# A change to a kernel

A Trainium2 kernel in Tile. Each change is traced through the code before it is run; then its result is given, and at the end why.

## The inputs

From the reference program:

~~~python
D_MODEL = 1024
BATCH = 1
SEQ = 2048
DEPTH = 1
DEC_BATCH = 8
DEC_SEQ = 16
PAST_LEN = 256
CHUNK = 64
WINDOW = 128
N_WIN_CHUNKS = WINDOW // CHUNK
ATTN_WIDTH = D_MODEL // 2
N_HEADS = 8
HEAD_DIM = ATTN_WIDTH // N_HEADS
N_KV_HEADS = 2
GQA_GROUP = N_HEADS // N_KV_HEADS
Q_DIM = N_HEADS * HEAD_DIM
KV_DIM = N_KV_HEADS * HEAD_DIM
POOL_WIDTH = D_MODEL - ATTN_WIDTH
POOL_WINDOWS = (2, 4, 8, 16)
N_POOL_GROUPS = len(POOL_WINDOWS)
POOL_GROUP_DIM = POOL_WIDTH // N_POOL_GROUPS
POOL_HIST = max(POOL_WINDOWS) - 1
IN_PROJ_DIM = Q_DIM + 2 * KV_DIM + POOL_WIDTH
D_FF = 4 * D_MODEL
PLE_DIM = 256
RMS_EPS = 1e-6
kernel_name = "hymba_swa_sink_pool_stream_step"
_drawn_inputs = setup_inputs
def setup_inputs(seed: int = 0) -> dict:
    key = jax.random.key(seed)
    ks = jax.random.split(key, 24)
    f32 = jnp.float32
    def nrm(k, shape, scale=1.0):
        return jax.random.normal(k, shape, f32) * scale
    def gain(k, shape):
        return 1.0 + 0.05 * jax.random.normal(k, shape, f32)
    return {
        "x_prompt": nrm(ks[0], (BATCH, SEQ, D_MODEL)),
        "x_sample": nrm(ks[1], (DEC_BATCH, DEC_SEQ, D_MODEL)),
        "cache_k": nrm(ks[2], (DEPTH, DEC_BATCH, WINDOW, N_KV_HEADS, HEAD_DIM)),
        "cache_v": nrm(ks[3], (DEPTH, DEC_BATCH, WINDOW, N_KV_HEADS, HEAD_DIM)),
        "state_pool": nrm(ks[4], (DEPTH, DEC_BATCH, POOL_HIST, POOL_WIDTH)),
        "p_prompt": nrm(ks[5], (DEPTH, BATCH, SEQ, PLE_DIM)),
        "p_sample": nrm(ks[6], (DEPTH, DEC_BATCH, DEC_SEQ, PLE_DIM)),
        "ln_mix": gain(ks[7], (DEPTH, D_MODEL)),
        "w_in": nrm(ks[8], (DEPTH, D_MODEL, IN_PROJ_DIM), D_MODEL ** -0.5),
        "attn_sinks": nrm(ks[9], (DEPTH, N_HEADS), 0.5),
        "g_attn_out": gain(ks[10], (DEPTH, ATTN_WIDTH)),
        "w_pool": nrm(ks[11], (DEPTH, N_POOL_GROUPS, POOL_GROUP_DIM, POOL_GROUP_DIM), POOL_GROUP_DIM ** -0.5),
        "pool_scale": 0.5 + 0.05 * jax.random.normal(ks[12], (DEPTH, POOL_WIDTH), f32),
        "g_pool_out": gain(ks[13], (DEPTH, POOL_WIDTH)),
        "w_out": nrm(ks[14], (DEPTH, D_MODEL, D_MODEL), D_MODEL ** -0.5),
        "ln_ffn": gain(ks[15], (DEPTH, D_MODEL)),
        "w_up": nrm(ks[16], (DEPTH, D_MODEL, D_FF), D_MODEL ** -0.5),
        "w_down": nrm(ks[17], (DEPTH, D_FF, D_MODEL), D_FF ** -0.5),
        "ln_ple": gain(ks[18], (DEPTH, D_MODEL)),
        "w_ple_gate": nrm(ks[19], (DEPTH, D_MODEL, D_MODEL), D_MODEL ** -0.5),
        "w_ple_proj": nrm(ks[20], (DEPTH, PLE_DIM, D_MODEL), PLE_DIM ** -0.5),
        "ln_final": gain(ks[21], (D_MODEL,)),
    }
def setup_inputs(seed=0):
    import zlib
    import numpy as np
    out = dict(_drawn_inputs(seed))
    spreads = {}
    factors = {'attn_sinks': 8.0, 'ln_ple': 25.7}
    for name, (base, spread) in spreads.items():
        noise = np.random.default_rng([zlib.crc32(name.encode()), seed]).standard_normal(out[name].shape)
        drawn = base * np.exp(spread * noise) if base else spread * noise
        out[name] = __import__('jax').numpy.asarray(drawn.astype(out[name].dtype))
    for name, factor in factors.items():
        out[name] = (out[name] * factor).astype(out[name].dtype)
    return out
~~~

## The kernel

This version passes the check below. Parts that the changes do not touch are left out, as marked.

~~~python
from contextlib import ExitStack
import concourse.bass as bass
import concourse.tile as tile
from concourse import mybir
from concourse._compat import with_exitstack
F32 = mybir.dt.float32
F32R = mybir.dt.float32r
I32 = mybir.dt.int32
AF = mybir.ActivationFunctionType
ALU = mybir.AluOpType
AX = mybir.AxisListType
PSUM = bass.MemoryType.PSUM
DRAM = bass.MemoryType.DRAM
P = 128
D = 1024
KT = D // P
SEQ = 2048
NSTREAM = 8
TDEC = 16
NSAMP = NSTREAM * TDEC
NTOK = SEQ + NSAMP
BLOCKS = [256, 384, 384, 384, 384, 384]
STARTS = [sum(BLOCKS[:i]) for i in range(len(BLOCKS))]
SEQ_A = "I0 P1 M0 A0 K0 S0 I1 P2 M1 K1 I2 R0 A1 O0 P3 F0 R1 M2 K2 I3 A2 O1 R2 M3 F1 P4 K3 O2 A3 F2 P5 R3 I4 M4 O3 A4 F3 K4 I5 R4 M5 K5 A5 O4 F4 R5"
NXR = 4
TAGS = ("ms ms ms ms ms").split()
LOENG = [lambda nc: nc.vector]
ADENG = [lambda nc: nc.gpsimd]
QLENG = lambda nc: nc.vector
NQ1, NQ2 = 12, 13
NWR, NWL, NWH = 6, 5, 5
ROWS = {"xr": NXR, "sqa": 5, "sqt": 2, "rt": 2, "ot": 2}
NPR = [128] + BLOCKS[1:]
TILE0 = [sum(NPR[:i]) // P for i in range(len(NPR))]
CUTS = [256, 620, 984, 1348, 1712, 2072, 2432]
HALVES = []
for t0, t1 in zip(CUTS, CUTS[1:]):
    HALVES.append([])
    while t0 < t1:
        u = t0 % NTOK
        b = max(i for i in range(len(BLOCKS)) if STARTS[i] <= u)
        e = min(t1 - t0, STARTS[b] + BLOCKS[b] - u)
        HALVES[-1].append((b, u - STARTS[b], u - STARTS[b] + e))
        t0 += e
HN = [sum(c1 - c0 for _, c0, c1 in h) for h in HALVES]
HSTART = [sum(HN[:i]) for i in range(len(HN))]
HMAX = max(HN)
OPS = ("B11", "T2", "B21", "T1", "T3", "B22", "T4")
WOPS = ("A11", "S2", "A12", "S1", "S3", "S4", "A22")
NMAX = max(BLOCKS)
NQT = 4
NG = 4
HIST = 15
POOL_W = (2, 4, 8, 16)
WINDOW = 128
FT = 32
FCH = 4
NCH = FT // FCH
NPAIR = FT // 2
EPS = 1e-6
NEG = -1.0e30
NKEY = WINDOW + TDEC
C_GMIX, C_GFFN, C_GPLE, C_GFIN, C_GOUT = 0, 8, 16, 24, 32
C_PSC = 40
C_SINK = 44
C_SINKC = 52
C_W = 53
@with_exitstack
def hymba_step(ctx: ExitStack, tc: tile.TileContext, ins, outs):
    nc = tc.nc
    (xT, pT, ckT, cv, spT, w_in, w_out, w_up, w_down, w_gate, w_ple, w_pool, cvec, cshape) = ins
    (yT, k_out, v_out, pool_p_out, pool_s_out) = outs
    def xblk(t, k, b):
        o = STARTS[b] * k * P
        return t[o : o + P * k * BLOCKS[b]].rearrange("(p k n) -> p k n", p=P, k=k)
    const = ctx.enter_context(tc.tile_pool(name="const", bufs=1))
    wp = ctx.enter_context(tc.tile_pool(name="wp", bufs=3))
    quads = ctx.enter_context(tc.tile_pool(name="quads", bufs=NQ1))
    tmp = ctx.enter_context(tc.tile_pool(name="tmp", bufs=3))
    dram = ctx.enter_context(tc.tile_pool(name="dram", bufs=1, space=DRAM))
    pst = ctx.enter_context(tc.tile_pool(name="pst", bufs=2, space=PSUM))
    nc.scalar.preload_act_table_set("natural_log_exp_and_others")
    cv_sb = const.tile([P, C_W], F32, name="cv_sb")
    nc.sync.dma_start(out=cv_sb, in_=cvec)
    ones = const.tile([P, P], F32, name="ones")
    eps_t = const.tile([P, 1], F32, name="eps_t")
    nc.vector.memset(ones, 1.0)
    nc.vector.memset(eps_t, EPS)
    def half(t, k, h):
        o = HSTART[h] * k * P
        return t[o : o + P * k * HN[h]].rearrange("(p k n) -> p k n", p=P, k=k)
    rsd = [dram.tile([P, n], F32, name=f"rsd{b}") for b, n in enumerate(BLOCKS)]
    x1d = [dram.tile([P, KT, n], F32, name=f"x1d{b}") for b, n in enumerate(BLOCKS)]
    PS_BUFS = {"mm": 2, "sc": 2, "tr": 2, "pv": 1, "ms": 1}
    def ps_tile(tag, nm):
        return pst.tile([P, 512], F32, tag=tag, name=nm, bufs=PS_BUFS[tag])
    cnt = [0]
    dn_ring = [0]
    def ps_dn(nm):
        dn_ring[0] += 1
        return ps_tile(("mm", "mm", "pv")[dn_ring[0] % 3], nm)
    class WU:
        def __init__(self, units):
            self.units = units
        def hi(self, k):
            return self.units[k // 4][0][:, k % 4, :]
        def lo(self, k):
            return self.units[k // 4][1][:, k % 4, :]
    def load_u(src, eng=None):
        raw = wp.tile([P, 4, P], F32, tag="wr", name="wraw", bufs=NWR)
        nc.sync.dma_start(out=raw, in_=src)
        cnt[0] += 1
        return split_u(raw, eng or (nc.vector if cnt[0] % 2 else nc.gpsimd))
    def split_u(raw, eng):
        hi = wp.tile([P, 4, P], F32R, tag="wh", name="whi", bufs=NWH)
        lo = wp.tile([P, 4, P], F32R, tag="wl", name="wlo", bufs=NWL)
        split(raw, hi, lo, eng)
        return hi, lo
    def load_w(src, ktiles):
        return WU([load_u(src[:, k : k + 4, :]) for k in range(0, ktiles, 4)])
    def mm3(ps, whl, xs, first=True, last=True):
        n = len(xs)
        for i, (wk, (xh, xl)) in enumerate(xs):
            nc.tensor.matmul(ps, lhsT=whl.hi(wk), rhs=xh, start=first and i == 0, stop=False)
            nc.tensor.matmul(ps, lhsT=whl.lo(wk), rhs=xh, start=False, stop=False)
            nc.tensor.matmul(ps, lhsT=whl.hi(wk), rhs=xl, start=False, stop=last and i == n - 1)
    def ks(xt, N, kk):
        return [(k, (at8(xt[0], k)[:, :N], at8(xt[1], k)[:, :N])) for k in kk]
    def at8(qs, k):
        return qs[k // 4][:, k % 4, :]
    def split(src, hi, lo, lo_eng):
        nc.scalar.copy(out=hi, in_=src)
        lo_eng.tensor_tensor(out=lo, in0=src, in1=hi.bitcast(F32), op=ALU.subtract)
    class SumSq:
        def __init__(self, n, acc=None):
            self.n = n
            self.acc = acc if acc is not None else tmp.tile([P, NMAX], F32, tag="sqa", name="sqa", bufs=5)
            self.first = True
            self.last_sig = None
        def add(self, ap, c0=0, eng=nc.gpsimd, t=None):
            n = ap.shape[-1]
            o = self.acc[:, c0 : c0 + n]
            if self.first:
                self.last = nc.scalar.activation(out=o, in_=ap, func=AF.Square)
                self.first = False
            else:
                t = (t if t is not None else tmp.tile([P, NMAX], F32, tag="sqt", name="sqt", bufs=2))[:, :n]
                self.last = nc.scalar.activation(out=t, in_=ap, func=AF.Square)
                eng.tensor_tensor(out=o, in0=o, in1=t, op=ALU.add)
        def rstd_dve(self, dim, pstile):
# ... lines 151 to 153 left out
            y, u = (tmp.tile([P, NMAX], F32, tag="rt", name="rs_t", bufs=2)[:, :n] for _ in range(2))
            v = self.acc[:, :n]
            V = nc.vector
# ... lines 157 to 167 left out
        def rstd_load(self, dim, pstile):
            last = self.last_sig if self.last_sig is not None else self.last
            with tc.issue_after(last.ins if hasattr(last, "ins") else last):
                nc.scalar.preload_act_table_set("natural_log_exp_and_others")
            return self.rstd(dim, pstile)
        def rstd(self, dim, pstile):
            n = self.n
            ps = pstile[:, :n]
            nc.tensor.matmul(ps, lhsT=ones, rhs=self.acc[:, :n], start=True, stop=True)
            return self.rstd_ps(dim, ps)
        def rstd_ps(self, dim, ps):
            n = self.n
            u = self.acc[:, :n]
            y = tmp.tile([P, NMAX], F32, tag="rt", name="rs_t", bufs=2)[:, :n]
            nc.scalar.activation(out=u, in_=ps, func=AF.Ln, scale=1.0 / dim, bias=eps_t)
            nc.scalar.activation(out=y, in_=u, func=AF.Exp, scale=-0.5)
            nc.vector.scalar_tensor_tensor(out=u, in0=ps, scalar=EPS * dim, in1=y, op0=ALU.add, op1=ALU.mult)
            nc.vector.scalar_tensor_tensor(out=u, in0=u, scalar=-0.5 / dim, in1=y, op0=ALU.mult, op1=ALU.mult)
            nc.vector.scalar_tensor_tensor(out=u, in0=u, scalar=1.5, in1=y, op0=ALU.add, op1=ALU.mult)
            return u
    def gain_split(src, g, hi, lo, eng):
        c = cv_sb[:, g : g + 1]
        nc.scalar.activation(out=hi, in_=src, func=AF.Copy, scale=c)
        eng.scalar_tensor_tensor(out=lo, in0=src, scalar=c, in1=hi.bitcast(F32), op0=ALU.mult, op1=ALU.subtract)
    def row_tile(nm):
        return tmp.tile([P, NMAX], F32, tag="xr", name=nm, bufs=NXR)
    def load_norm(b, src, g, hl, rstd):
        N = BLOCKS[b]
        sq = SumSq(N)
        for k in range(KT):
            x = row_tile("x")[:, :N]
            nc.sync.dma_start(out=x, in_=src[:, k, :])
            gain_split(x, g + k, at8(hl[0], k)[:, :N], at8(hl[1], k)[:, :N], LOENG[k % len(LOENG)](nc))
            sq.add(x, eng=ADENG[k % len(ADENG)](nc))
        return rstd(sq)
    def hl_tile(nm):
        return tuple(
            [quads.tile([P, 4, NMAX], F32R, tag="q4", name=nm + c, bufs=NQ1) for _ in range(2)] for c in "hl"
        )
    state = {}
    nb = len(BLOCKS)
    def out_rstd(b):
        st_b = state[b]
        st_b["rb"] = st_b["sqb"].rstd(512, ps_tile(TAGS[3], "ps_ms"))
        st_b["ra"] = st_b["sqa"].rstd(512, ps_tile(TAGS[3], "ps_ms"))
    def out_proj(b, fill=()):
        N = BLOCKS[b]
        st_b = state[b]
        if "rb" not in st_b:
            out_rstd(b)
        rb, ra = st_b["rb"], st_b["ra"]
        sq = st_b["sq1"] = SumSq(N)
        for d in range(KT):
            whl = load_w(w_out[d], KT)
            xr = row_tile("xr")[:, :N]
            nc.sync.dma_start(out=xr, in_=xblk(xT, KT, b)[:, d, :])
            pb_ = ps_tile("mm", "ps_ob")[:, :N]
            mm3(pb_, whl, ks(st_b["mx"], N, range(4, 8)))
            pa_ = ps_tile("mm", "ps_oa")[:, :N]
            mm3(pa_, whl, ks(st_b["mx"], N, range(0, 4)))
            t = tmp.tile([P, NMAX], F32, tag="ot", name="ot", bufs=2)[:, :N]
            nc.vector.tensor_tensor(out=t, in0=pb_, in1=rb, op=ALU.mult)
            nc.gpsimd.tensor_tensor(out=xr, in0=xr, in1=t, op=ALU.add)
            t = tmp.tile([P, NMAX], F32, tag="ot", name="ot", bufs=2)[:, :N]
            nc.vector.tensor_tensor(out=t, in0=pa_, in1=ra, op=ALU.mult)
            nc.vector.tensor_tensor(out=xr, in0=xr, in1=t, op=ALU.add)
            nc.sync.dma_start(out=x1d[b][:, d, :], in_=xr)
            sq.add(xr, eng=nc.gpsimd)
            if d % 2 and fill:
                fill.pop(0)()
    def out_fin(b):
        rs = state[b]["sq1"].rstd(D, ps_tile("ms", "ps_ms"))
        nc.sync.dma_start(out=rsd[b], in_=rs)
    with tc.tile_pool(name="pa", bufs=2) as pa:
        mask = pa.tile([P, 256], F32, name="mask", bufs=1)
        ident = pa.tile([P, P], F32, name="ident", bufs=1)
        invc = pa.tile([P, NG, 16], F32, name="invc", bufs=1)
        pgain = pa.tile([P, NG], F32, name="pgain", bufs=1)
        nsink = pa.tile([P, 9], F32, name="nsink", bufs=1)
        wpool_h = pa.tile([P, NG, P], F32R, name="wpool_h", bufs=1)
        wpool_l = pa.tile([P, NG, P], F32R, name="wpool_l", bufs=1)
        NVP = 7
        vph = [pa.tile([P, 192], F32R, name=f"vph{i}", bufs=1) for i in range(NVP)]
        vpl = [pa.tile([P, 192], F32R, name=f"vpl{i}", bufs=1) for i in range(NVP)]
        ext = pa.tile([P, NG, HIST + NMAX], F32, name="ext", bufs=1)
        smp_v = pa.tile([P, NSAMP], F32, name="smp_v", bufs=1)
        def consts():
            nc.sync.dma_start(out=mask, in_=cshape[:, 0:256])
            nc.sync.dma_start(out=ident, in_=cshape[:, 256:384])
            nc.sync.dma_start(out=invc, in_=cshape[:, 384:448].rearrange("p (g j) -> p g j", g=NG))
            wpool_raw = pa.tile([P, NG, P], F32, tag="at", name="wpool_raw", bufs=3)
            nc.sync.dma_start(out=wpool_raw, in_=w_pool)
            split(wpool_raw, wpool_h, wpool_l, nc.gpsimd)
            nc.vector.tensor_scalar(
                out=nsink, in0=cv_sb[:, C_SINK : C_SINK + 9], scalar1=-1.0, scalar2=None, op0=ALU.mult
            )
            nc.vector.tensor_tensor(
                out=pgain, in0=cv_sb[:, C_PSC : C_PSC + NG], in1=cv_sb[:, C_GOUT + 4 : C_GOUT + 8], op=ALU.mult
            )
            for t in vph + vpl:
                nc.gpsimd.memset(t[:, 64:128].bitcast(F32), 0.0)
            nc.gpsimd.memset(ext[:, :, 0:HIST], 0.0)
        def pool_mix(b, L):
            st_b = state[b]
            mh, ml = st_b["mx"]
            for g, w in enumerate(POOL_W):
# ... lines 274 to 276 left out
                while step < w:
                    nxt = pa.tile([P, HIST + NMAX], F32, tag="pt", name="pt", bufs=2)
# ... lines 279 to 287 left out
                dt = pa.tile([P, HIST + NMAX], F32, tag="pt", name="dt", bufs=2)[:, :L]
# ... lines 289 to 297 left out
                t = pa.tile([P, HIST + NMAX], F32, tag="pt", name="sqb", bufs=2)[:, :L] if g else o
# ... lines 299 to 305 left out
        def pool_mix4(b, src, S, L, col):
            W = HIST + L
            w2 = [
                pa.tile([P, NQT, 256], F32, tag="pm", name="pw").rearrange("p a k -> p (a k)")[
# ... lines 310 to 323 left out
            dt = pa.tile([P, NQT, P], F32, tag="at", name="dt4", bufs=3)
            for g, w in enumerate(POOL_W):
# ... lines 326 to 329 left out
                if S == 1:
                    h16 = pa.tile([P, 16], F32, tag="h16", name="h16", bufs=1)
# ... lines 332 to 341 left out
            bt = pa.tile([P, NQT, P], F32, tag="at", name="bt4", bufs=3)
# ... lines 343 to 345 left out
        def put_a(b, po, c, st_b_sq=None, g0=0):
# ... lines 347 to 349 left out
            t = pa.tile([P, NQT, P], F32, tag="at", name="at", bufs=3)
# ... lines 351 to 354 left out
            a = pa.tile([P, NQT, P], F32, tag="at", name="ag", bufs=3)
# ... lines 356 to 358 left out
        def attn_tile(b, i):
# ... lines 360 to 365 left out
            J = (1,) if first else (0, 1)
            c0 = 128 if first else 0
            nk = 256 - c0
            st = pa.tile([P, 4, 8], F32, tag="st", name="st")
            rmax, negm, den, esk = (st[:, j, :] for j in range(4))
            pt = []
            for kv in range(2):
                r = slice(kv * 64, kv * 64 + 64)
                pm = pa.tile([P, NQT, 256], F32, tag="pm", name="pm")
# ... lines 375 to 416 left out
            for kv in range(2):
                for j in J:
# ... lines 419 to 421 left out
                    ph = pa.tile([P, NQT, P], F32R, tag="ph", name="ph")
                    pl = pa.tile([P, NQT, P], F32R, tag="pl", name="pl")
# ... lines 424 to 431 left out
        def attn_sample(b, c):
            st_b = state[b]
            qh, ql = st_b["q"]
            kh, kl = st_b["k"]
            rm = pa.tile([P, 4, NSTREAM], F32, tag="st", name="rm")
            sv = nsink[:, 8:9]
            asm = pa.tile([P, NQT, P], F32, tag="at", name="asm", bufs=3)
            for s in range(NSTREAM):
                ps = ps_tile("sc", "ps_ssc")
                o = ps[:, :NKEY]
                buf = pa.tile([P, NQT, P], F32, tag="at", name="sbuf", bufs=3).rearrange("p t q -> p (t q)")
                qbd, cvs, kc = buf[:, 0:P], buf[:, P : 2 * P], buf[:, 2 * P : 2 * P + NKEY]
                new = slice(s * TDEC, (s + 1) * TDEC)
                nc.sync.dma_start(out=kc[:, 0:WINDOW], in_=ckT[:, s, :])
                nc.sync.dma_start(out=cvs, in_=cv[:, s, :])
                nc.vector.memset(qbd, 0.0)
                for kv in range(2):
                    r = slice(kv * 64, kv * 64 + 64)
                    qn = (r, slice(None), slice(c + s * TDEC, c + (s + 1) * TDEC))
                    nc.vector.tensor_tensor(
                        out=qbd[r, kv * 64 : kv * 64 + 64].rearrange("p (t q) -> p t q", t=NQT),
                        in0=qh[qn].bitcast(F32), in1=ql[qn].bitcast(F32), op=ALU.add,
                    )
                kn = (slice(None), slice(WINDOW + c + s * TDEC, WINDOW + c + (s + 1) * TDEC))
                nc.vector.tensor_tensor(
                    out=kc[:, WINDOW:NKEY], in0=kh[kn].bitcast(F32), in1=kl[kn].bitcast(F32), op=ALU.add
                )
                nc.tensor.matmul(o, lhsT=qbd, rhs=kc, start=True, stop=True)
                mx, ng, dn, ek = (rm[:, i, s : s + 1] for i in range(4))
                nc.vector.tensor_reduce(out=mx, in_=o, axis=AX.X, op=ALU.max)
                nc.vector.tensor_scalar(out=ng, in0=mx, scalar1=-0.125, scalar2=sv, op0=ALU.mult, op1=ALU.min)
                nc.vector.tensor_tensor(out=ek, in0=ng, in1=sv, op=ALU.subtract)
                nc.scalar.activation(out=ek, in_=ek, func=AF.Exp)
                pm, ptc = kc, qbd
                ptn = buf[0:TDEC, 2 * P : 4 * P].rearrange("p (a q) -> p a q", a=2)
                nc.scalar.activation(out=pm, in_=o, func=AF.Exp, scale=0.125, bias=ng, accum_out=dn)
                nc.vector.tensor_tensor(out=dn, in0=dn, in1=ek, op=ALU.add)
                nc.vector.reciprocal(out=dn, in_=dn)
                nc.vector.tensor_scalar(out=pm, in0=pm, scalar1=dn, scalar2=None, op0=ALU.mult)
                tp = ps_tile("tr", "ps_str").rearrange("p (t q) -> p t q", t=NQT)
                nc.tensor.transpose(tp[:, 0, :], pm[:, 0:128], ident)
                nc.tensor.transpose(tp[0:TDEC, 1, :], pm[:, 128:NKEY], ident)
                nc.tensor.transpose(tp[0:TDEC, 2, :], smp_v[:, new], ident)
                nc.scalar.copy(out=ptc, in_=tp[:, 0, :])
                nc.vector.tensor_copy(out=ptn, in_=tp[0:TDEC, 1:3, :])
                oo = tp[:, 3, :]
                nc.tensor.matmul(oo, lhsT=cvs, rhs=ptc, start=True, stop=False)
                nc.tensor.matmul(oo, lhsT=ptn[:, 1, :], rhs=ptn[:, 0, :], start=False, stop=True)
                for kv in range(2):
                    r = slice(kv * 64, kv * 64 + 64)
                    nc.scalar.copy(
                        out=asm[r, :, s * TDEC : (s + 1) * TDEC],
                        in_=oo[r, kv * 64 : kv * 64 + 64].rearrange("p (t q) -> p t q", t=NQT),
                    )
            put_a(b, asm, c)
        def prologue0():
            N = BLOCKS[0]
            xh, xl = hl_tile("xn")
            src = xblk(xT, KT, 0)
            w0 = []
            ps = ps_tile("ms", "ps_ms")[:, :N]
            sq = SumSq(N)
            xt = [pa.tile([P, NQT, 256], F32, tag="pm", name="x0").rearrange("p a k -> p (a k)") for _ in range(2)]
            xt += [pa.tile([P, NQT, P], F32, tag="at", name="x0", bufs=3).rearrange("p a k -> p (a k)") for _ in range(2)]
            xt = [xt[i // 2][:, i % 2 * N : i % 2 * N + N] for i in range(4)] + [t[:, :N] for t in xt[2:]]
            for k in range(KT):
                x = xt[k] if k < len(xt) else row_tile("x0")[:, :N]
                nc.sync.dma_start(out=x, in_=src[:, k, :])
                if k < 2:
                    w0.append(load_u(w_in[0][:, 4 * k : 4 * k + 4, :], eng=nc.vector))
                gain_split(x, C_GMIX + k, at8(xh, k)[:, :N], at8(xl, k)[:, :N], nc.vector)
                if k % 2:
                    nc.scalar.activation(out=x, in_=x, func=AF.Square)
                else:
                    nc.gpsimd.tensor_tensor(out=x, in0=x, in1=x, op=ALU.mult)
                nc.tensor.matmul(ps, lhsT=ones, rhs=x, start=k == 0, stop=k == KT - 1)
            state[0] = {"xn": (xh, xl), "w0": WU(w0), "rs": sq.rstd_ps(D, ps)}
        def prologue(b):
            xn = hl_tile("xn")
            rs = load_norm(b, xblk(xT, KT, b), C_GMIX, xn, lambda sq: sq.rstd(D, ps_tile(TAGS[4], "ps_ms")))
            state[b] = {"xn": xn, "rs": rs}
        def in_proj(b):
            N = BLOCKS[b]
            samp, last = b == 0, b == nb - 1
            NP = NPR[b]
            st_b = state[b]
            kh = pa.tile([P, WINDOW + NMAX], F32R, tag="kh", name="kh")
            kl = pa.tile([P, WINDOW + NMAX], F32R, tag="kl", name="kl")
            qh = pa.tile([P, NQT, NMAX], F32R, tag="qh", name="qh")
            ql = pa.tile([P, NQT, NMAX], F32R, tag="ql", name="ql")
            st_b["q"], st_b["k"] = (qh, ql), (kh, kl)
            if b:
                pn = NPR[b - 1]
                for a, o in zip((kh, kl), state[b - 1]["k"]):
                    nc.gpsimd.tensor_copy(out=a[:, 0:WINDOW], in_=o[:, pn : pn + WINDOW].bitcast(F32))
                nc.gpsimd.tensor_copy(out=ext[:, :, 0:HIST], in_=ext[:, :, pn : pn + HIST])
            if samp:
                o = HIST + NP
                exs = ext[:, :, o : o + NSTREAM * (HIST + TDEC)].rearrange("p g (s l) -> p g s l", s=NSTREAM)
                for g in range(NG):
                    nc.sync.dma_start(out=exs[:, g, :, 0:HIST], in_=spT[:, g])
                st_b["exs"] = exs
            for e in range(10):
                rs = st_b["rs"]
                whl = st_b["w0"] if b == 0 and e == 0 else load_w(w_in[e], KT)
                ps = ps_tile("mm", "ps_in")[:, :N]
                mm3(ps, whl, ks(st_b["xn"], N, range(KT)))
                if e == 1 or e >= 6:
                    z = None
                else:
                    z = tmp.tile([P, NMAX], F32, tag="ot", name="z", bufs=2)[:, :N]
                    nc.vector.tensor_tensor(out=z, in0=ps, in1=rs, op=ALU.mult)
                if e == 0:
                    split(z, kh[:, WINDOW : WINDOW + N], kl[:, WINDOW : WINDOW + N], nc.vector)
                    if samp:
                        nc.sync.dma_start(out=k_out[:, WINDOW:], in_=z[:, NP:N])
                    if last:
                        nc.sync.dma_start(out=k_out[:, 0:WINDOW], in_=z[:, NP - WINDOW : NP])
                elif e == 1:
                    vT = row_tile("vT")
                    nc.vector.tensor_tensor(out=vT[:, :N], in0=ps, in1=rs, op=ALU.mult)
                    if samp:
                        nc.gpsimd.tensor_copy(out=smp_v, in_=vT[:, NP:N])
                        nc.sync.dma_start(out=v_out[:, WINDOW:], in_=vT[:, NP:N])
                    if last:
                        nc.sync.dma_start(out=v_out[:, 0:WINDOW], in_=vT[:, NP - WINDOW : NP])
                    for i in range(NP // P):
                        gt = TILE0[b] + i
                        tp = ps_tile(TAGS[0], "ps_vt")[:, :P]
                        nc.tensor.transpose(tp, vT[:, i * P : (i + 1) * P], ident)
                        sp = lambda t: t.rearrange("p (a c) -> p a c", c=64)[:, 0:3:2, :]
                        split(
                            tp.rearrange("p (a c) -> p a c", c=64), sp(vph[gt % NVP]), sp(vpl[gt % NVP]), nc.vector
# ... lines 565 to 568 left out
                else:
# ... lines 570 to 573 left out
                    if samp:
                        nc.vector.tensor_tensor(
                            out=exs[:, g, :, HIST : HIST + TDEC],
                            in0=ps[:, NP:N].rearrange("p (s q) -> p s q", s=NSTREAM),
                            in1=rs[:, NP:N].rearrange("p (s q) -> p s q", s=NSTREAM),
                            op=ALU.mult,
                        )
        def mixers(b):
            N = BLOCKS[b]
            st_b = state[b]
            st_b["mx"] = hl_tile("mx")
            st_b["sqb"] = SumSq(N)
            st_b["sqa"] = SumSq(N)
        def attn(b):
            for i in range(NPR[b] // P):
                attn_tile(b, i)
        def pool(b):
            if b:
                pool_mix(b, NPR[b])
            else:
                pool_mix4(b, state[b]["exs"], NSTREAM, TDEC, P)
                for g in range(NG):
                    nc.sync.dma_start(out=pool_s_out[:, g], in_=state[b]["exs"][:, g, :, TDEC : TDEC + HIST])
                pool_mix4(b, ext[:, :, : HIST + P].rearrange("p g (s l) -> p g s l", s=1), 1, P, 0)
            if b == nb - 1:
                nc.sync.dma_start(out=pool_p_out, in_=ext[:, :, NPR[b] : NPR[b] + HIST])
        acts = {
            "P": prologue, "I": in_proj, "M": mixers, "A": attn, "K": pool, "S": lambda b: attn_sample(b, NPR[b]),
            "R": out_rstd, "O": out_proj, "F": out_fin,
        }
        prologue0()
        consts()
        for step in SEQ_A.split():
            acts[step[0]](int(step[1]))
    with tc.tile_pool(name="pb", bufs=2) as pb:
        Q1, Q2 = 0, 1
        free = [NQ1, NQ2]
        pool_of = {}
        def take(nm, prefer=Q2):
            p = prefer if free[prefer] else 1 - prefer
            assert free[p], nm
            free[p] -= 1
            if p == Q1:
                t = quads.tile([P, 4, NMAX], F32R, tag="q4", name=nm, bufs=NQ1)
            else:
                t = pb.tile([P, 4, HMAX], F32R, tag="q4b", name=nm, bufs=NQ2)
            pool_of[id(t)] = (p, t)
            return t
        def drop(*ts):
            for t in ts:
                free[pool_of.pop(id(t))[0]] += 1
        def row(tag, nm, n, dt=F32):
            return tmp.tile([P, NMAX], dt, tag=tag, name=nm, bufs=ROWS[tag])[:, :n]
        def pieces(h):
            o = 0
            for b, c0, c1 in HALVES[h]:
                yield b, slice(c0, c1), slice(o, o + c1 - c0)
                o += c1 - c0
        ops, acc, hq, x2, sqs = {}, {}, {}, {}, {}
        up_ring = [0]
        free[Q1] -= 4
        def comb_begin(s):
            ops[s] = {o: (take(o + "h"), take(o + "l")) for o in OPS}
            n = HN[2 * s]
            rs = [row("sqa", "rs1", n) for _ in range(2)]
            for i in range(2):
                for b, c, o in pieces(2 * s + i):
                    nc.sync.dma_start(out=rs[i][:, o], in_=rsd[b][:, c])
            return rs
        def comb(s, rs, k):
            n = HN[2 * s]
            r = {}
            for kk in range(2):
                for i in range(2):
                    x = r[kk, i] = row("xr", "xc", n)
                    kt = k + 4 * kk
                    for b, c, o in pieces(2 * s + i):
                        nc.sync.dma_start(out=x[:, o], in_=x1d[b][:, kt, c])
                    nc.vector.scalar_tensor_tensor(
                        out=x, in0=x, scalar=cv_sb[:, C_GFFN + kt : C_GFFN + kt + 1], in1=rs[i],
                        op0=ALU.mult, op1=ALU.mult,
                    )
            def put(o, x):
                h, l = ops[s][o]
                split(x, h[:, k, :n], l[:, k, :n], nc.vector)
            def sub(x, a, b):
                nc.gpsimd.tensor_tensor(out=x, in0=a, in1=b, op=ALU.subtract)
            b11, b12, b21, b22 = r[0, 0], r[0, 1], r[1, 0], r[1, 1]
            put("B11", b11)
            sub(b11, b12, b11)
            put("T1", b11)
            put("B22", b22)
            sub(b12, b22, b12)
            put("T3", b12)
            sub(b22, b22, b11)
            put("T2", b22)
            put("B21", b21)
            sub(b21, b21, b22)
            put("T4", b21)
        def comb_steps(s):
            box = []
            return [lambda: box.append(comb_begin(s)) or comb(s, box[0], 0)] + [
                lambda k=k: comb(s, box[0], k) for k in range(1, 4)
            ]
        def up(s, p):
            n = HN[2 * s]
            raw_u = lambda nm: wp.tile([P, 4, P], F32, tag="wr", name=nm, bufs=NWR)
            sum_u = lambda nm: pb.tile([P, 4, P], F32, tag="ws", name=nm, bufs=3)
            raw = {}
            for nm, f, k0 in (("A11", 2 * p, 0), ("A21", 2 * p + 1, 0), ("A22", 2 * p + 1, 4), ("A12", 2 * p, 4)):
                raw[nm] = raw_u(nm)
                nc.sync.dma_start(out=raw[nm], in_=w_up[f][:, k0 : k0 + 4, :])
            def wsum(o, a, b, op):
                nc.gpsimd.tensor_tensor(out=raw[o], in0=raw[a], in1=raw[b], op=op)
            raw["S1"], raw["S2"] = sum_u("S1"), sum_u("S2")
            wsum("S1", "A21", "A22", ALU.add)
            wsum("S2", "S1", "A11", ALU.subtract)
            wt = {"A11": split_u(raw["A11"], nc.vector), "S2": split_u(raw["S2"], nc.vector)}
            raw["S3"] = raw["A21"]
            wsum("S3", "A11", "A21", ALU.subtract)
            raw["S4"] = sum_u("S4")
            wsum("S4", "A12", "S2", ALU.subtract)
            for nm, eng in zip(WOPS[2:], (nc.gpsimd, nc.vector, nc.vector, nc.vector, nc.gpsimd)):
                wt[nm] = split_u(raw[nm], eng)
            def prod(w, o):
                up_ring[0] += 1
                ps = ps_tile(("sc", "tr")[up_ring[0] % 2], "ps_up")[:, :n]
                xh, xl = ops[s][o]
                mm3(ps, WU([wt[w]]), [(k, (xh[:, k, :n], xl[:, k, :n])) for k in range(4)])
                return ps
            hh, hl = hq[s, p] = take("hh"), take("hl")
            def hidden(x, i):
                nc.vector.scalar_tensor_tensor(out=x, in0=x, scalar=0.0, in1=x, op0=ALU.max, op1=ALU.mult)
                split(x, hh[:, i, :n], hl[:, i, :n], nc.vector)
            def add(o, a, b):
                nc.vector.tensor_tensor(out=o, in0=a, in1=b, op=ALU.add)
            x11 = row("rt", "x11", n)
            nc.scalar.copy(out=x11, in_=prod("A11", "B11"))
            u = row("ot", "u", n)
            add(u, prod("S2", "T2"), x11)
            add(x11, prod("A12", "B21"), x11)
            hidden(x11, 0)
            v = row("sqt", "v", n)
            add(v, prod("S1", "T1"), u)
            p7 = prod("S3", "T3")
            add(u, p7, u)
            x22 = row("rt", "x22", n)
            add(x22, p7, v)
            hidden(x22, 3)
            add(v, prod("S4", "B22"), v)
            hidden(v, 1)
            add(u, prod("A22", "T4"), u)
            hidden(u, 2)
            if p == NPAIR - 1:
                drop(*[t for o in OPS for t in ops[s][o]])
        def down_unit(c, d):
            return load_u(w_down[c * (KT // 2) + d // 2][:, 4 * (d % 2) : 4 * (d % 2) + 4, :])
        def down_one(s, c, d, h, wu):
            n = HN[h]
            i = h - 2 * s
            ps = ps_dn("ps_dn")[:, :n]
            xs = []
            for j in range(4):
                hh, hl = hq[s, 2 * c + j // 2]
                xs.append((j, (hh[:, 2 * (j % 2) + i, :n], hl[:, 2 * (j % 2) + i, :n])))
            mm3(ps, wu, xs)
            a = acc[h][d // 4][:, d % 4, :n].bitcast(F32)
            nc.vector.tensor_tensor(out=a, in0=ps, in1=a, op=ALU.add)
            return a
        def acc_load(s):
            for h in (2 * s, 2 * s + 1):
                acc[h] = [take("acc", Q1) for _ in range(2)]
                for i in range(2):
                    for b, c, o in pieces(h):
                        nc.sync.dma_start(
                            out=acc[h][i][:, :, o].bitcast(F32), in_=x1d[b][:, 4 * i : 4 * i + 4, c]
                        )
        def down(s, c):
            for d in range(KT):
                wu = WU([down_unit(c, d)])
                for h in (2 * s, 2 * s + 1):
                    down_one(s, c, d, h, wu)
            drop(*hq[s, 2 * c], *hq[s, 2 * c + 1])
        def down_last(s, fill):
            c = NPAIR // 2 - 1
            for h in (2 * s, 2 * s + 1):
                n = HN[h]
                if h % 2:
                    drop(*[t for q in x2[h - 1] for t in q])
                else:
                    drop(*hq[s, 2 * c], *hq[s, 2 * c + 1])
                x2[h] = [(take("x2h"), take("x2l")) for _ in range(2)]
                sq = sqs[h] = SumSq(n)
                for d in range(KT):
                    a = down_one(s, c, d, h, WU([down_unit(c, d)]))
                    xh, xl = x2[h][d // 4]
                    gain_split(a, C_GPLE + d, xh[:, d % 4, :n], xl[:, d % 4, :n], nc.vector)
                    sq.add(a, eng=nc.gpsimd)
                    if d % 2 and fill:
                        fill.pop(0)()
        def tail(s, h):
            n = HN[h]
            rs = sqs[h].rstd_load(D, ps_tile("ms", "ps_ms"))
            pt = []
            for k in range(2):
                l, hi, r = row("xr", "ptl", n, F32R), row("xr", "pth", n, F32R), row("rt", "ptr", n)
                nc.sync.dma_start(out=r, in_=half(pT, 2, h)[:, k, :])
                split(r, hi, l, nc.gpsimd)
                pt.append((hi, l))
            sq = sqs[h] = SumSq(n)
            very_last = h == len(HALVES) - 1
            xs = [(k, (x2[h][k // 4][0][:, k % 4, :n], x2[h][k // 4][1][:, k % 4, :n])) for k in range(KT)]
            for d in range(KT):
                if d % 2 == 0:
                    wpl = WU([load_u(w_ple[d // 2], eng=nc.gpsimd)])
                whl = WU([load_u(w_gate[d][:, 4 * i : 4 * i + 4, :], eng=nc.gpsimd) for i in range(2)])
                pe = ps_dn("ps_ple")[:, :n]
                mm3(pe, wpl, [(2 * (d % 2) + k, pt[k]) for k in range(2)])
                ps = ps_dn("ps_gt")[:, :n]
                mm3(ps, whl, xs)
                sg = row("ot", "sg", n)
                nc.vector.tensor_tensor(out=sg, in0=ps, in1=rs, op=ALU.mult)
                sq.last_sig = nc.scalar.activation(out=sg, in_=sg, func=AF.Sigmoid)
                nc.vector.tensor_tensor(out=sg, in0=pe, in1=sg, op=ALU.mult)
                a = acc[h][d // 4][:, d % 4, :n].bitcast(F32)
                nc.vector.tensor_tensor(out=a, in0=a, in1=sg, op=ALU.add)
                sq.add(a, eng=nc.vector)
                if very_last:
                    nc.scalar.activation(out=a, in_=a, func=AF.Copy, scale=cv_sb[:, C_GFIN + d : C_GFIN + d + 1])
            if h % 2:
                drop(*[t for q in x2[h] for t in q])
        def finish(h):
            n = HN[h]
            very_last = h == len(HALVES) - 1
            if very_last:
                rs = sqs[h].rstd_load(D, ps_tile("ms", "ps_ms"))
            else:
                rs = sqs[h].rstd_dve(D, ps_tile("ms", "ps_ms"))
            for k in range(KT):
                q = acc[h][k // 4].bitcast(F32)
                a = q[:, k % 4, :n]
                if very_last:
                    (nc.gpsimd if k in (3, 7) else nc.vector).tensor_tensor(out=a, in0=a, in1=rs, op=ALU.mult)
                else:
                    nc.vector.scalar_tensor_tensor(
                        out=a, in0=a, scalar=cv_sb[:, C_GFIN + k : C_GFIN + k + 1], in1=rs,
                        op0=ALU.mult, op1=ALU.mult,
                    )
                if k % 2:
                    (nc.scalar if very_last and k % 4 == 3 else nc.sync).dma_start(
                        out=half(yT, KT, h)[:, k - 1 : k + 1, :], in_=q[:, k % 4 - 1 : k % 4 + 1, :n]
                    )
            drop(*acc[h])
        st = comb_steps(0)
        out_proj(5, st)
        for f in st:
            f()
        out_fin(5)
        free[Q1] += 4
        for s in range(3):
            last = s == 2
            if s == 0:
                up(s, 0)
                up(s, 1)
            else:
                up(s, 0)
                finish(2 * s - 2)
                tail(s - 1, 2 * s - 1)
                up(s, 1)
                finish(2 * s - 1)
            up(s, 2)
            acc_load(s)
            for c in range(NPAIR // 2 - 1):
                down(s, c)
                up(s, 2 * c + 3)
                if 2 * c + 4 < NPAIR:
                    up(s, 2 * c + 4)
            fill = [] if last else comb_steps(s + 1)
            down_last(s, fill)
            for f in fill:
                f()
            tail(s, 2 * s)
            if last:
                finish(2 * s)
                tail(s, 2 * s + 1)
                finish(2 * s + 1)
def _prep(i):
    import numpy as np
    c = np.ascontiguousarray
    def blocked(full, k):
        full = full.reshape(NTOK, k, P)
        return np.concatenate(
            [full[s : s + n].transpose(2, 1, 0).reshape(-1) for s, n in zip(STARTS, BLOCKS)]
        )
    def halved(full, k):
        full = np.concatenate([full, full]).reshape(2 * NTOK, k, P)
        return np.concatenate([full[a:e].transpose(2, 1, 0).reshape(-1) for a, e in zip(CUTS, CUTS[1:])])
    def stripes(w):
        kk, e = w.shape
        return c(w.reshape(kk // P, P, e // P, P).transpose(2, 1, 0, 3))
    def cols(v):
        return v.reshape(-1, P).T
    def tokens(prompt, sample):
        return np.concatenate([prompt[: NPR[0]], sample.reshape(NSAMP, -1), prompt[NPR[0] :]])
# ... lines 878 to 881 left out
    )
    w_in = i["w_in"][0]
    w_in = np.concatenate([w_in[:, 512:640], w_in[:, 640:768], w_in[:, :512][:, qperm], w_in[:, 768:]], axis=1)
    w_out = i["w_out"][0]
    w_out = np.concatenate([w_out[:512][qperm], w_out[512:]], axis=0)
# ... lines 887 to 926 left out
_OUTS = [
# ... lines 928 to 933 left out
def build(nc, shapes):
    ins = [nc.dram_tensor("in_" + n, s, F32, kind="ExternalInput").ap() for n, s in shapes]
    outs = [nc.dram_tensor("out_" + n, s, F32, kind="ExternalOutput").ap() for n, s in _OUTS]
    with tile.TileContext(nc, schedule_with_timeline_sim=True) as tc:
        hymba_step(tc, ins, outs)
# ... lines 939 to 951 left out
    def kvo(a):
        a = np.ascontiguousarray(a.T)
        return a[:P].reshape(1, 1, WINDOW, 2, 64), a[P:].reshape(1, NSTREAM, TDEC, 2, 64)
# ... lines 955 to 967 left out
~~~

## The check

Each version is built for the chip and then run in the instruction-level simulator with its race detector on. The run must end, and the outputs must be finite and agree with the reference within bounds. A version can fail by a data race, a semaphore race, a deadlock, NaN or inf, wrong values, a read of memory that it has not written, or a refusal by the build. The simulator fills memory that was never written with NaN and refuses most reads of bytes that still belong to an earlier tile. Tile gives a tile its slot at its first write; tiles of one tag take their slots in the order in which the code first writes them, while other ready work may be reordered; a deadlock over slots is found when the kernel is built.

## Change 1, to the kernel above

~~~diff
--- before.py
+++ after.py
@@ -21,18 +21,18 @@
 NTOK = SEQ + NSAMP
 BLOCKS = [256, 384, 384, 384, 384, 384]
 STARTS = [sum(BLOCKS[:i]) for i in range(len(BLOCKS))]
-SEQ_A = "I0 P1 M0 A0 K0 S0 I1 P2 M1 K1 I2 R0 A1 O0 P3 F0 R1 M2 K2 I3 A2 O1 R2 M3 F1 P4 K3 O2 A3 F2 P5 R3 I4 M4 O3 A4 F3 K4 I5 R4 M5 K5 A5 O4 F4 R5"
+SEQ_A = "I0 P1 M0 A0 K0 S0 I1 P2 M1 K1 I2 R0 A1 O0 P3 F0 R1 M2 K2 I3 A2 O1 R2 M3 F1 P4 K3 O2 A3 F2 P5 R3 I4 C0 M4 O3 A4 C1 F3 K4 I5 C2 R4 M5 K5 C3 A5 O4 F4 R5"
 NXR = 4
 TAGS = ("ms ms ms ms ms").split()
 LOENG = [lambda nc: nc.vector]
 ADENG = [lambda nc: nc.gpsimd]
 QLENG = lambda nc: nc.vector
-NQ1, NQ2 = 12, 13
+NQ1, NQ2 = 12, 12
 NWR, NWL, NWH = 6, 5, 5
 ROWS = {"xr": NXR, "sqa": 5, "sqt": 2, "rt": 2, "ot": 2}
 NPR = [128] + BLOCKS[1:]
 TILE0 = [sum(NPR[:i]) // P for i in range(len(NPR))]
-CUTS = [256, 620, 984, 1348, 1712, 2072, 2432]
+CUTS = [256, 624, 992, 1360, 1728, 2080, 2432]
 HALVES = []
 for t0, t1 in zip(CUTS, CUTS[1:]):
     HALVES.append([])
@@ -116,8 +116,26 @@
         lo = wp.tile([P, 4, P], F32R, tag="wl", name="wlo", bufs=NWL)
         split(raw, hi, lo, eng)
         return hi, lo
-    def load_w(src, ktiles):
-        return WU([load_u(src[:, k : k + 4, :]) for k in range(0, ktiles, 4)])
+    saved = {}
+    def load_w(src, ktiles, key, b):
+        if key in saved:
+            units = []
+            for dh, dl in saved[key]:
+                hi = wp.tile([P, 4, P], F32R, tag="wh", name="whi", bufs=NWH)
+                lo = wp.tile([P, 4, P], F32R, tag="wl", name="wlo", bufs=NWL)
+                nc.sync.dma_start(out=hi.bitcast(F32), in_=dh)
+                nc.sync.dma_start(out=lo.bitcast(F32), in_=dl)
+                units.append((hi, lo))
+            return WU(units)
+        units = [load_u(src[:, k : k + 4, :]) for k in range(0, ktiles, 4)]
+        if b == 1:
+            saved[key] = []
+            for i, (hi, lo) in enumerate(units):
+                dh, dl = (dram.tile([P, 4, P], F32, name=f"ws{key}{i}{c}") for c in "hl")
+                nc.sync.dma_start(out=dh, in_=hi.bitcast(F32))
+                nc.sync.dma_start(out=dl, in_=lo.bitcast(F32))
+                saved[key].append((dh, dl))
+        return WU(units)
     def mm3(ps, whl, xs, first=True, last=True):
         n = len(xs)
         for i, (wk, (xh, xl)) in enumerate(xs):
@@ -218,7 +236,7 @@
         rb, ra = st_b["rb"], st_b["ra"]
         sq = st_b["sq1"] = SumSq(N)
         for d in range(KT):
-            whl = load_w(w_out[d], KT)
+            whl = load_w(w_out[d], KT, f"o{d}", b)
             xr = row_tile("xr")[:, :N]
             nc.sync.dma_start(out=xr, in_=xblk(xT, KT, b)[:, d, :])
             pb_ = ps_tile("mm", "ps_ob")[:, :N]
@@ -235,6 +253,57 @@
             sq.add(xr, eng=nc.gpsimd)
             if d % 2 and fill:
                 fill.pop(0)()
+    def row(tag, nm, n, dt=F32):
+        return tmp.tile([P, NMAX], dt, tag=tag, name=nm, bufs=ROWS[tag])[:, :n]
+    def pieces(h):
+        o = 0
+        for b, c0, c1 in HALVES[h]:
+            yield b, slice(c0, c1), slice(o, o + c1 - c0)
+            o += c1 - c0
+    comb_dram = [
+        {o: [dram.tile([P, 4, HN[2 * s]], F32, name=f"cd{s}{o}{c}") for c in "hl"] for o in OPS} for s in range(3)
+    ]
+    comb_rs = {}
+    def comb(s, k, row_hl):
+        n = HN[2 * s]
+        if k == 0:
+            comb_rs[s] = [row("sqa", "rs1", n) for _ in range(2)]
+            for i in range(2):
+                for b, c, o in pieces(2 * s + i):
+                    nc.sync.dma_start(out=comb_rs[s][i][:, o], in_=rsd[b][:, c])
+        rs = comb_rs[s]
+        r = {}
+        for kk in range(2):
+            for i in range(2):
+                x = r[kk, i] = row("xr", "xc", n)
+                kt = k + 4 * kk
+                for b, c, o in pieces(2 * s + i):
+                    nc.sync.dma_start(out=x[:, o], in_=x1d[b][:, kt, c])
+                nc.vector.scalar_tensor_tensor(
+                    out=x, in0=x, scalar=cv_sb[:, C_GFFN + kt : C_GFFN + kt + 1], in1=rs[i],
+                    op0=ALU.mult, op1=ALU.mult,
+                )
+        def put(o, x):
+            h, l = row_hl("ch", n), row_hl("cl", n)
+            split(x, h, l, nc.vector)
+            for t, d in zip((h, l), comb_dram[s][o]):
+                nc.sync.dma_start(out=d[:, k, :], in_=t.bitcast(F32))
+        def sub(x, a, b):
+            nc.gpsimd.tensor_tensor(out=x, in0=a, in1=b, op=ALU.subtract)
+        b11, b12, b21, b22 = r[0, 0], r[0, 1], r[1, 0], r[1, 1]
+        put("B11", b11)
+        sub(b11, b12, b11)
+        put("T1", b11)
+        put("B22", b22)
+        sub(b12, b22, b12)
+        put("T3", b12)
+        sub(b22, b22, b11)
+        put("T2", b22)
+        put("B21", b21)
+        sub(b21, b21, b22)
+        put("T4", b21)
+    def comb_first(k):
+        comb(0, k, lambda nm, n: wp.tile([P, 512], F32R, tag="wr", name=nm, bufs=NWR)[:, :n])
     def out_fin(b):
         rs = state[b]["sq1"].rstd(D, ps_tile("ms", "ps_ms"))
         nc.sync.dma_start(out=rsd[b], in_=rs)
@@ -533,7 +602,7 @@
                 st_b["exs"] = exs
             for e in range(10):
                 rs = st_b["rs"]
-                whl = st_b["w0"] if b == 0 and e == 0 else load_w(w_in[e], KT)
+                whl = st_b["w0"] if b == 0 and e == 0 else load_w(w_in[e], KT, f"i{e}", b)
                 ps = ps_tile("mm", "ps_in")[:, :N]
                 mm3(ps, whl, ks(st_b["xn"], N, range(KT)))
                 if e == 1 or e >= 6:
@@ -599,7 +668,7 @@
                 nc.sync.dma_start(out=pool_p_out, in_=ext[:, :, NPR[b] : NPR[b] + HIST])
         acts = {
             "P": prologue, "I": in_proj, "M": mixers, "A": attn, "K": pool, "S": lambda b: attn_sample(b, NPR[b]),
-            "R": out_rstd, "O": out_proj, "F": out_fin,
+            "R": out_rstd, "O": out_proj, "F": out_fin, "C": comb_first,
         }
         prologue0()
         consts()
@@ -622,63 +691,19 @@
         def drop(*ts):
             for t in ts:
                 free[pool_of.pop(id(t))[0]] += 1
-        def row(tag, nm, n, dt=F32):
-            return tmp.tile([P, NMAX], dt, tag=tag, name=nm, bufs=ROWS[tag])[:, :n]
-        def pieces(h):
-            o = 0
-            for b, c0, c1 in HALVES[h]:
-                yield b, slice(c0, c1), slice(o, o + c1 - c0)
-                o += c1 - c0
         ops, acc, hq, x2, sqs = {}, {}, {}, {}, {}
         up_ring = [0]
         free[Q1] -= 4
-        def comb_begin(s):
-            ops[s] = {o: (take(o + "h"), take(o + "l")) for o in OPS}
+        def comb_load(s, names):
             n = HN[2 * s]
-            rs = [row("sqa", "rs1", n) for _ in range(2)]
-            for i in range(2):
-                for b, c, o in pieces(2 * s + i):
-                    nc.sync.dma_start(out=rs[i][:, o], in_=rsd[b][:, c])
-            return rs
-        def comb(s, rs, k):
-            n = HN[2 * s]
-            r = {}
-            for kk in range(2):
-                for i in range(2):
-                    x = r[kk, i] = row("xr", "xc", n)
-                    kt = k + 4 * kk
-                    for b, c, o in pieces(2 * s + i):
-                        nc.sync.dma_start(out=x[:, o], in_=x1d[b][:, kt, c])
-                    nc.vector.scalar_tensor_tensor(
-                        out=x, in0=x, scalar=cv_sb[:, C_GFFN + kt : C_GFFN + kt + 1], in1=rs[i],
-                        op0=ALU.mult, op1=ALU.mult,
-                    )
-            def put(o, x):
-                h, l = ops[s][o]
-                split(x, h[:, k, :n], l[:, k, :n], nc.vector)
-            def sub(x, a, b):
-                nc.gpsimd.tensor_tensor(out=x, in0=a, in1=b, op=ALU.subtract)
-            b11, b12, b21, b22 = r[0, 0], r[0, 1], r[1, 0], r[1, 1]
-            put("B11", b11)
-            sub(b11, b12, b11)
-            put("T1", b11)
-            put("B22", b22)
-            sub(b12, b22, b12)
-            put("T3", b12)
-            sub(b22, b22, b11)
-            put("T2", b22)
-            put("B21", b21)
-            sub(b21, b21, b22)
-            put("T4", b21)
-        def comb_steps(s):
-            box = []
-            return [lambda: box.append(comb_begin(s)) or comb(s, box[0], 0)] + [
-                lambda k=k: comb(s, box[0], k) for k in range(1, 4)
-            ]
+            for o in names:
+                ops.setdefault(s, {})[o] = (take(o + "h"), take(o + "l"))
+                for t, d in zip(ops[s][o], comb_dram[s][o]):
+                    nc.sync.dma_start(out=t[:, :, :n].bitcast(F32), in_=d)
         def up(s, p):
             n = HN[2 * s]
             raw_u = lambda nm: wp.tile([P, 4, P], F32, tag="wr", name=nm, bufs=NWR)
-            sum_u = lambda nm: pb.tile([P, 4, P], F32, tag="ws", name=nm, bufs=3)
+            sum_u = lambda nm: pb.tile([P, 4, P], F32, tag="ws", name=nm, bufs=2)
             raw = {}
             for nm, f, k0 in (("A11", 2 * p, 0), ("A21", 2 * p + 1, 0), ("A22", 2 * p + 1, 4), ("A12", 2 * p, 4)):
                 raw[nm] = raw_u(nm)
@@ -771,15 +796,21 @@
                     sq.add(a, eng=nc.gpsimd)
                     if d % 2 and fill:
                         fill.pop(0)()
+        pts = {}
+        def row_p(nm, n):
+            return pb.tile([P, HMAX], F32R, tag="pq", name=nm, bufs=4)[:, :n]
+        def embed_load(h):
+            n = HN[h]
+            pts[h] = []
+            for k in range(2):
+                l, hi, r = row_p("ptl", n), row_p("pth", n), row("xr", "ptr", n)
+                nc.sync.dma_start(out=r, in_=half(pT, 2, h)[:, k, :])
+                split(r, hi, l, nc.gpsimd)
+                pts[h].append((hi, l))
         def tail(s, h):
             n = HN[h]
             rs = sqs[h].rstd_load(D, ps_tile("ms", "ps_ms"))
-            pt = []
-            for k in range(2):
-                l, hi, r = row("xr", "ptl", n, F32R), row("xr", "pth", n, F32R), row("rt", "ptr", n)
-                nc.sync.dma_start(out=r, in_=half(pT, 2, h)[:, k, :])
-                split(r, hi, l, nc.gpsimd)
-                pt.append((hi, l))
+            pt = pts[h]
             sq = sqs[h] = SumSq(n)
             very_last = h == len(HALVES) - 1
             xs = [(k, (x2[h][k // 4][0][:, k % 4, :n], x2[h][k // 4][1][:, k % 4, :n])) for k in range(KT)]
@@ -824,37 +855,37 @@
                         out=half(yT, KT, h)[:, k - 1 : k + 1, :], in_=q[:, k % 4 - 1 : k % 4 + 1, :n]
                     )
             drop(*acc[h])
-        st = comb_steps(0)
-        out_proj(5, st)
-        for f in st:
-            f()
+        comb_load(0, OPS)
+        out_proj(5)
         out_fin(5)
         free[Q1] += 4
         for s in range(3):
             last = s == 2
-            if s == 0:
-                up(s, 0)
-                up(s, 1)
-            else:
-                up(s, 0)
+            up(s, 0)
+            if s:
                 finish(2 * s - 2)
+                embed_load(2 * s - 1)
                 tail(s - 1, 2 * s - 1)
-                up(s, 1)
+            up(s, 1)
+            if s:
                 finish(2 * s - 1)
             up(s, 2)
             acc_load(s)
             for c in range(NPAIR // 2 - 1):
                 down(s, c)
+                if not last and 1 <= c <= 4:
+                    comb(s + 1, c - 1, row_p)
                 up(s, 2 * c + 3)
                 if 2 * c + 4 < NPAIR:
                     up(s, 2 * c + 4)
-            fill = [] if last else comb_steps(s + 1)
-            down_last(s, fill)
-            for f in fill:
-                f()
+            embed_load(2 * s)
+            down_last(s, [] if last else [lambda o=o: comb_load(s + 1, [o]) for o in OPS[:6]])
+            if not last:
+                comb_load(s + 1, OPS[6:])
             tail(s, 2 * s)
             if last:
                 finish(2 * s)
+                embed_load(2 * s + 1)
                 tail(s, 2 * s + 1)
                 finish(2 * s + 1)
 def _prep(i):
~~~

### Trace

1. Hunks in order.
 - `SEQ_A` gains C0 to C3 between I4 and A5.
 - `NQ2` goes from 13 to 12, and `CUTS` moves, so `HN` is 368, 368, 368, 368, 352, 352.
 - `load_w` gets `key, b`. At b == 1 the split weights go to DRAM tiles; later blocks load them into tags "wh" and "wl".
 - `row`, `pieces` and `comb` move up. `comb` writes `comb_dram` through staging tiles, and its rstd rows `comb_rs` (tag "sqa") stay in use over k = 0..3. `comb_first` stages in tag "wr".
 - In phase two `comb_load` replaces `comb_begin`, "ws" has 2 bufs, new tag "pq" has 4, and `embed_load` is split from `tail`.
 - The final loop is re-ordered around these.

2. `load_w`. `saved[key]` is filled in I1 and O1 (b == 1) and first read in I2 and O2. In `SEQ_A`, I1 precedes I2 and O1 precedes O2. The bytes are written by `nc.sync.dma_start(out=dh, in_=hi.bitcast(F32))` over the whole [P, 4, P]. Keys "i0".."i9" and "o0".."o7" are distinct. I0 with e = 0 uses `w0` and O0 saves nothing, so both are harmless. The values are the already rounded pair, so the products do not change. DRAM tiles are tracked like any other tile.

3. `CUTS` by hand.
 - Half 0 is block 1 columns 0:368; half 1 is block 1 368:384 plus block 2 0:352.
 - Half 2 is block 2 352:384 plus block 3 0:336; half 3 is block 3 336:384 plus block 4 0:320.
 - Half 4 is block 4 320:384 plus block 5 0:288; half 5 is block 5 288:384 plus block 0 0:256.
 - `n = HN[2 * s]` equals its partner in every pair, and 368 fits one PSUM bank of 512 fp32.
 - C0 reads `rsd[1]`, `rsd[2]`, `x1d[1]` and `x1d[2]`; F1 and F2 stand before C0. No unwritten DRAM is read there.

4. Space in pool "pb". The "q4b" tag went from 13 × 4 × 364 × 4 = 75,712 bytes to 12 × 4 × 368 × 4 = 70,656. "ws" loses 2,048. "pq" adds 4 × 368 × 4 = 5,888. The net is 1,216 bytes less, so this cannot cause a refusal. The new "wr" tile [P, 512] has the bytes of [P, 4, P].

5. The `assert free[p]` runs while the code is traced, so it would come first. Both pools counted together:
 - Q1 has 8 after the reserve and Q2 has 12. `comb_load(0, OPS)` takes 14, leaving 6; then +4 gives 10.
 - up 0, 1, 2 take 6, leaving 4; `acc_load` takes 4, leaving 0. Each `down` gives back 4 and two `up` calls take 4.
 - At c = 6: 4 back, 2 taken, and the 14 ops dropped give 16.
 - `down_last`, even half: +4, −4, four fills −8, leaving 8. Odd half: +4, −4, two fills −4, leaving 4. The last load leaves 2.
 - s = 1: `up` 0; `finish` 2; `tail` 6; `up` 4; `finish` 6; `up` 4; `acc_load` 0. It never asks below zero, and s = 2 starts the same way.
 The assert holds.

6. Does `comb_rs` fit in tag "sqa", which has 5 slots? The life of each user along `SEQ_A` from F1, from the code:
 - P(b): first write in `load_norm`; `rstd_ps` returns `u = self.acc[:, :n]`, kept as `st_b["rs"]` and read through e = 9 of I(b).
 - `sqb` and `sqa` of b: written by the pool and attention steps, and turned into `rb`, `ra` (the same bytes) by R(b). They are read in every d of O(b): `in1=rb`, `in1=ra`.
 - `sq1` of b: first written by `sq.add(xr, ...)` at d = 0 of O(b), last read in F(b).
 - rs1 twice: written at k == 0, read by `in1=rs[i]` until C3.

7. The count along `SEQ_A` from F1:
 - After F1 the live tiles are sqb2 and sqa2: 2.
 - P4 makes 3, K3 makes 4, and O2 makes 5 with sq1_2, then frees sqb2 and sqa2: 3.
 - A3 makes 4, F2 frees one: 3. P5 makes 4. I4 frees P4: 3, namely sqb3, sqa3 and P5.
 - Before the change, O3 made this 4, which fits.
 - Now C0 adds two rs1 rows: 5 of 5. Then M4 only creates tiles, and O3 needs a slot for sq1_3: a sixth.

8. Can any of the five be released before sq1_3 is written?
 - rb3 and ra3 need O3 to reach d = 7.
 - P5's row needs all of I5.
 - The rs1 rows need C3.

 First, O3 itself. Its d = 0 Square (`out=o, in_=ap`) has no slot, so xr row 0 stays held. Suppose the most generous reordering: d = 1 and d = 2 Square into the two "sqt" slots and release their xr rows. Both "sqt" tiles then wait for the add into `o`. Row 3 cannot be squared, and rows 4 and 5 take the released slots and also stick. The four "xr" slots hold rows 0, 3, 4 and 5. Row 6 has no slot, and d = 6's two "ot" products can only wait for it, filling both "ot" slots. Then d = 7 cannot write `t`, so rb3 and ra3 stay in use.

9. Could C1 to C3 or I5 overtake? C1's `row("xr", "xc", n)` is behind O3's rows 6 and 7 in the "xr" order, so C3 is unreachable and the rs1 rows stay. I5 writes `z` in tag "ot" at e = 0, behind O3's "ot" tiles, and `vT` in "xr" likewise; its matmul results therefore are not drained, and its last use of `rs` is not reached. All three ways out close on O3, which waits for one of them.

10. Do omitted lines alter this? The hidden bodies of `pool_mix` and `put_a` only determine where within K3 and A3 sqb3 and sqa3 are first written. R3 reads both through `rhs=self.acc[:, :n]`, so they hold slots before C0. The count does not rest on anything unseen.

11. Remaining places, briefly. `embed_load(h)` precedes each `tail(s, h)`, so `pts[h]` exists. All 28 DRAM tiles' slices per s... correction: 7 ops × 2 gives 14 tiles per s, each with k = 0..3 written. s = 0 by C0 to C3, later ones by c = 1..4 in the loop before `comb_load(s + 1, ...)`. The new copies and DMAs touch SBUF and DRAM only, which is legal. The physical slot order of "q4" and "q4b" in `down_last` is not followed further, since it lies later.

12. Weighing: data coverage, space and the traced asserts hold. The fault met first, on every schedule, is the sixth "sqa" tile in O3, with all five slots bound to work behind or inside O3. The forecast is a slot deadlock found when the kernel is built.

Verdict before the run: it deadlocks (chance of passing: 4 in 100).

### Result

The version deadlocked.

~~~text
DeadlockException: Deadlock detected!
Tile sqa_5746 (needed by I-5790, InstActivation from kernel.py::162) is waiting for a slot of tag 'sqa' (without tag= or offset=, a tile's tag is its name) of pool 'tmp' (bufs=5); all of that tag's slots are held by rs1_5675, rs1_5676, sqa_4327, sqa_4328, sqa_5221.
Tile xr_6029 (needed by I-6030, InstDMACopy from kernel.py::241) is waiting for a slot of tag 'xr' (without tag= or offset=, a tile's tag is its name) of pool 'tmp' (bufs=4); all of that tag's slots are held by xr_5755, xr_5891, xr_5937, xr_5983.
Tile sqt_5926 (needed by I-5927, InstActivation from kernel.py::166) is waiting for a slot of tag 'sqt' (without tag= or offset=, a tile's tag is its name) of pool 'tmp' (bufs=2); all of that tag's slots are held by sqt_5834, sqt_5880.
Tile ot_6103 (needed by I-6104, InstTensorTensor from kernel.py::247) is waiting for a slot of tag 'ot' (without tag= or offset=, a tile's tag is its name) of pool 'tmp' (bufs=2); all of that tag's slots are held by ot_6057, ot_6060.
Tile ps_in_6633 (needed by I-6634, InstMatmult from kernel.py::142) is waiting for a slot of tag 'mm' of pool 'pst' (bufs=2); all of that tag's slots are held by ps_oa_6090, ps_ob_6077.
Tile whi_6715 (needed by I-6717, InstDMACopy from kernel.py::126) is waiting for a slot of tag 'wh' of pool 'wp' (bufs=5); all of that tag's slots are held by whi_6625, whi_6629, whi_6663, whi_6667, whi_6711.
Tile wlo_6716 (needed by I-6718, InstDMACopy from kernel.py::127) is waiting for a slot of tag 'wl' of pool 'wp' (bufs=5); all of that tag's slots are held by wlo_6626, wlo_6630, wlo_6664, wlo_6668, wlo_6712.
Tile ag_6475 (needed by I-6476, InstTensorTensor from kernel.py::426) is waiting for a slot of tag 'at' of pool 'pa' (bufs=3); all of that tag's slots are held by at_6227, at_6349, at_6471.
If the tiles on a line above must be live at the same time, raise bufs= for their tag or give some of them another tag.
[cut]
~~~

## Trying a fix

Steps 7 and 8 found it: sqa_5746 is sq1_3; the five holders match rs1_5675 and rs1_5676 from C0, sqb3, sqa3 (sqa_4327, sqa_4328) and P5's sqa_5221. The repair must put C0's first writes behind O3, which frees two tiles; a sixth buffer would need unproven space.

~~~diff
--- before.py
+++ after.py
@@ -22,5 +22,5 @@
 BLOCKS = [256, 384, 384, 384, 384, 384]
 STARTS = [sum(BLOCKS[:i]) for i in range(len(BLOCKS))]
-SEQ_A = "I0 P1 M0 A0 K0 S0 I1 P2 M1 K1 I2 R0 A1 O0 P3 F0 R1 M2 K2 I3 A2 O1 R2 M3 F1 P4 K3 O2 A3 F2 P5 R3 I4 C0 M4 O3 A4 C1 F3 K4 I5 C2 R4 M5 K5 C3 A5 O4 F4 R5"
+SEQ_A = "I0 P1 M0 A0 K0 S0 I1 P2 M1 K1 I2 R0 A1 O0 P3 F0 R1 M2 K2 I3 A2 O1 R2 M3 F1 P4 K3 O2 A3 F2 P5 R3 I4 M4 O3 C0 A4 C1 F3 K4 I5 C2 R4 M5 K5 C3 A5 O4 F4 R5"
 NXR = 4
 TAGS = ("ms ms ms ms ms").split()
~~~

O3 peaks at four and leaves P5 and sq1_3. C0 makes four, A4 five; F3 frees one before K4, I5 one before K5, C3 two before A5, and O4 ends at five again. No count exceeds five. The remaining risk lies in phase two: two "ws" slots need S1's split ahead of S4, and x2 of the odd half waits for the even tail. Both waits appear to resolve. Chance of passing: 80 in 100.

The patched version passed the check.

The run confirms that the moved C0 breaks the "sqa" cycle and that both waits named in the forecast resolve in the build. It cures the fault for the check; it was not run on a chip. The five counted at A4 and at K4 rests partly on left-out lines. O4 peaks at five and, once sqb4 and sqa4 are released, leaves three. The forecast's "must" is too strong: by the same count, a C0 that stays ahead of O3 would also fit if each of C0 to C3 loaded its own rs1 rows and kept none across O3. The patch gives up C0's place ahead of O3, while C1 to C3 stay where the change put them.

## Why change 1 failed

The deciding rule is that a tile takes its slot at its first write, in code order within its tag, and keeps it until its last use; the section on the check states the first half. Before the change no rs1 rows were live at O3, since `comb_begin(0)` ran only in phase two, inside `out_proj(5, st)`. O3's `sq1` was then the fourth tile of five.

On a chip. The build stops while the instructions are being ordered, so no program exists and nothing reaches a chip.

The trace in hindsight. The forecast was right, and by the true cause. Steps 6 to 8 decided it: the count along `SEQ_A` recounts correctly, and step 8's held rows and full "sqt" and "ot" slots agree with the message.

Step 9 stops I5 at `z`. The message shows it stopped earlier still: its first matmul never runs, since `ps_in_6633` waits for an "mm" slot, and both are held by O3's `ps_oa_6090` and `ps_ob_6077`.

The last sentence of step 10, "The count does not rest on anything unseen", is false: the printed lines do not show that no left-out line writes a further tile of tag "sqa". The five holders in the message confirm the count itself. The "q4"/"q4b" order left open in step 11 is answered by the patched version's build.

To carry over. When a change starts later-phase work early and keeps its tiles across other steps, list every live tile of each tag it uses at each step in between. Then check whether any holder can be released without the step that needs the next slot.
